# A change to a kernel

A Trainium2 kernel in Tile for eight cores. Each change is traced through the code before it is run; then its result is given, and at the end why.

## The inputs

From the reference program:

~~~python
D_MODEL = 1024
BATCH = 1
SEQ = 512
DEPTH = 1
HEAD_DIM = 64
A_HEADS = 8
A_WIDTH = A_HEADS * HEAD_DIM
DECAY_LORA = 64
ICLR_LORA = 64
GATE_LORA = 160
GN_EPS = 64e-5
B_HEADS = 8
B_WIDTH = B_HEADS * HEAD_DIM
MOBA_BLOCK = 256
MOBA_TOP_K = 3
MOBA_Q_CHUNK = 16
FFN_HIDDEN = ((8 * D_MODEL // 3 + 255) // 256) * 256
RMS_EPS = 1e-6
SHIFT_WIDTH = 3 * A_WIDTH + DECAY_LORA + ICLR_LORA + GATE_LORA
PROJ_WIDTH = SHIFT_WIDTH + 3 * B_WIDTH + 2 * D_MODEL
kernel_name = "hybrid_rwkv7_moba_gated_block"
_drawn_inputs = setup_float32
def setup_float32(seed: int = 0) -> dict:
    key = jax.random.key(0)
    ks = jax.random.split(key, 22)
    L = DEPTH
    f32 = jnp.float32
    def nrm(k, shape, scale):
        return jax.random.normal(k, shape, f32) * scale
    return {
        "x": nrm(ks[0], (BATCH, SEQ, D_MODEL), 1.0),
        "norm_mix_g": 1.0 + nrm(ks[1], (L, D_MODEL), 0.02),
        "w_in": nrm(ks[2], (L, D_MODEL, PROJ_WIDTH), D_MODEL ** -0.5),
        "mu_shift": jax.random.uniform(ks[3], (L, SHIFT_WIDTH), f32),
        "w0": jax.random.uniform(ks[4], (L, A_WIDTH), f32, -6.0, 0.0),
        "w_decay_up": nrm(ks[5], (L, DECAY_LORA, A_WIDTH), 0.5 * DECAY_LORA ** -0.5),
        "a0": nrm(ks[6], (L, A_WIDTH), 0.5),
        "w_iclr_up": nrm(ks[7], (L, ICLR_LORA, A_WIDTH), ICLR_LORA ** -0.5),
        "w_gate_up": nrm(ks[8], (L, GATE_LORA, A_WIDTH), GATE_LORA ** -0.5),
        "k_k": 0.85 + nrm(ks[9], (L, A_WIDTH), 0.05),
        "k_a": 1.0 + nrm(ks[10], (L, A_WIDTH), 0.05),
        "r_k": nrm(ks[11], (L, A_HEADS, HEAD_DIM), 0.1),
        "ln_x_w": 1.0 + nrm(ks[12], (L, A_WIDTH), 0.02),
        "ln_x_b": nrm(ks[13], (L, A_WIDTH), 0.02),
        "w_up_a": nrm(ks[14], (L, A_WIDTH, D_MODEL), A_WIDTH ** -0.5),
        "w_up_b": nrm(ks[15], (L, B_WIDTH, D_MODEL), B_WIDTH ** -0.5),
        "w_o": nrm(ks[16], (L, D_MODEL, D_MODEL), D_MODEL ** -0.5),
        "norm_ffn_g": 1.0 + nrm(ks[17], (L, D_MODEL), 0.02),
        "w_ffn_in": nrm(ks[18], (L, D_MODEL, 2 * FFN_HIDDEN), D_MODEL ** -0.5),
        "w_ffn_out": nrm(ks[19], (L, FFN_HIDDEN, D_MODEL), FFN_HIDDEN ** -0.5),
        "norm_final_g": 1.0 + nrm(ks[20], (D_MODEL,), 0.02),
    }
def setup_float32(seed=0):
    import zlib
    import numpy as np
    out = dict(_drawn_inputs(seed))
    spreads = {}
    factors = {'norm_mix_g': 3.801,
     'w_decay_up': 7.212,
     'k_k': 27.079,
     'k_a': 3.041,
     'ln_x_w': 61.998,
     'ln_x_b': 59.278,
     'norm_ffn_g': 11.659,
     'norm_final_g': 8.763}
    for name, (base, spread) in spreads.items():
        noise = np.random.default_rng([zlib.crc32(name.encode()), seed]).standard_normal(out[name].shape)
        drawn = base * np.exp(spread * noise) if base else spread * noise
        out[name] = __import__('jax').numpy.asarray(drawn.astype(out[name].dtype))
    for name, factor in factors.items():
        out[name] = (out[name] * factor).astype(out[name].dtype)
    return out
def setup_inputs():
    return {k: jnp.asarray(v).astype(jnp.bfloat16) for k, v in setup_float32(0).items()}
~~~

## The kernel

This version passes the check below. Parts that the changes do not touch are left out, as marked.

~~~python
import contextlib
import ml_dtypes
import numpy as np
import concourse.bass as bass
from concourse import mybir
BF = mybir.dt.bfloat16
F = mybir.dt.float32
ALU = mybir.AluOpType
ACT = mybir.ActivationFunctionType
KAPPA = 0.5 * float(np.exp(-0.5))
GROUPS = [list(range(8))]
def input_shard_spec():
    eight = ("core_a", "core_b", "hbm")
    spec = {"x": (None, eight, None), "w_ffn_out": (None, eight, None), "r_k": (None, eight, None)}
    for n in ("w0", "a0", "k_k", "k_a", "ln_x_w", "ln_x_b"):
        spec[n] = (None, eight)
    for n in ("w_decay_up", "w_iclr_up"):
        spec[n] = (None, None, eight)
    return spec
def _consts():
    p = np.arange(128)
    c = {}
    c["ident"] = np.eye(128)
    same = (p[:, None] // 64) == (p[None, :] // 64)
# ... lines 25 to 51 left out
def kernel(tc, ins, outs):
# ... lines 53 to 55 left out
    with contextlib.ExitStack() as st:
        sb = st.enter_context(tc.sbuf_pool(name="sb", bufs=1))
        pp = st.enter_context(tc.psum_pool(name="pp", bufs=1))
        cnt = [0]
        def S(shape, dt=BF, name=None, tag=None, bufs=1):
            cnt[0] += 1
            nm = f"{name or 's'}_{cnt[0]}"
            return sb.tile(shape, dt, name=nm, tag=tag or nm, bufs=bufs)
        BUFS = {"pj": 3, "ch": 4, "tp": 1}
        def PM(tag, shape=(128, 512), dt=F):
            cnt[0] += 1
            return pp.tile(list(shape), dt, name=f"{tag}_{cnt[0]}", tag=tag, bufs=BUFS[tag])
        sync, act, dve, pe, pool = nc.sync, nc.scalar, nc.vector, nc.tensor, nc.gpsimd
        mm = pe.matmul
        def load(dst, src, **kw):
            sync.dma_start(out=dst, in_=src, **kw)
        def colv(ap):
            return ap.rearrange("(p o) -> p o", o=1)
        xt = S([64, 1024], name="xt")
# ... lines 75 to 79 left out
        def C(k):
            o, n = ccol[k]
            return cst[:, o : o + n]
# ... lines 83 to 85 left out
        g2 = S([128, 8], name="g2")
        w_in = ins["w_in"][0].rearrange("(k p) c -> p k c", p=128)
        def cols(base, n=64):
            return w_in[:, :, bass.ds(pid * n + base, n)]
        wl = S([128, 8, 128], name="wl")
        load(wl[:], w_in[:, :, 1536:1664])
        wkr = S([128, 8, 128], name="wkr")
        load(wkr[:, :, 0:64], cols(512))
        load(wkr[:, :, 64:128], cols(0))
        prm = S([128, 12], name="prm")
        prf = S([128, 12], F, name="prf")
        pool.memset(prm[:], 0.0)
        mu = ins["mu_shift"][0]
        load(prm[0:64, 0:3], mu[0:1536].rearrange("(a h c) -> h c a", a=3, h=8)[bass.ds(pid, 1)].rearrange("h c a -> (h c) a"), allow_slow_non_contiguous=True)
        load(prm[:, 8:9], colv(mu[1536:1664]))
        for j, n in enumerate(("w0", "a0", "k_k", "k_a")):
            pool.dma_start(out=prm[0:64, 3 + j : 4 + j], in_=colv(ins[n][0]))
        wda = S([128, 64], name="wda")
        load(wda[0:64], ins["w_decay_up"][0])
        load(wda[64:128], ins["w_iclr_up"][0])
        man2 = tc.manual_schedule(engines={mybir.EngineType.PE, mybir.EngineType.Activation, mybir.EngineType.DVE, mybir.EngineType.Pool})
        man2.__enter__()
        dz = S([128, 512], name="dz")
        dve.memset(dz[:, 0:256], 0.0)
        pool.memset(dz[:, 256:512], 0.0)
        wm = PM("pj")
        def warm(n, cols_=512):
            for _ in range(n):
                mm(wm[:, 0:cols_], dz[:, 0:128], dz[:, 0:cols_], start=True, stop=True)
        warm(6)
        halfneg = S([128, 4], F, name="halfneg")
        pool.memset(halfneg[:], -0.5)
        KA = S([128, 512], name="KA")
        QA = S([128, 512], name="QA")
        mugd = S([128, 2], name="mugd")
        c21 = S([128, 2], F, name="c21")
        rmask = S([128, 256], BF, name="rmask")
        dve.memset(rmask[:], 1.0)
        dve.memset(rmask[:].rearrange("p (c t) -> p c t", t=64)[:, :, 0:1], 0.0)
        dve.memset(KA[64:128, :], 0.0)
        dve.memset(KA[64:65, :], 1.0)
        dve.memset(QA[64:128, :], 0.0)
        dve.memset(QA[96:98, :], 1.0)
        pool.memset(mugd[:], 0.0)
        pool.memset(c21[64:128, :], -0.5)
        Pt = [S([128, 4, 65], BF, name="Pt") for _ in range(2)]
        VB = [S([128, 2, 65], BF, name="VB") for _ in range(2)]
        for n in range(2):
            pool.memset(Pt[n][:, :, 0:1], 1.0)
            pool.memset(VB[n][:, :, 64:65], 1.0)
        hT = S([128, 9, 512], name="hT", tag="hT")
        dve.memset(hT[:, 0, :], 0.0)
        identf = S([128, 128], F, name="identf")
        pool.tensor_copy(identf[:], ident)
        onec = S([128, 1], name="onec")
        pool.memset(onec[:], 1.0)
        junk = S([64, 2, 512], BF, name="junk")
        ss1 = S([64, 2], F, name="ss1")
        act.activation(junk[:, 0, :], xt[:, 0:512], ACT.Square, scale=1.0 / 32, accum_out=ss1[:, 0:1])
        dve.scalar_tensor_tensor(junk[:, 1, :], xt[:, 512:1024], 1.0 / 1024, xt[:, 512:1024], ALU.mult, ALU.mult, accum_out=ss1[:, 1:2])
        ptx = PM("tp", (128, 8, 64), BF)
        for k in range(8):
            pe.transpose(ptx[:, k, :], xt[:, 128 * k : 128 * k + 128], ident[0:64, 0:64])
        ms1 = S([64, 1], F, name="ms1")
        dve.scalar_tensor_tensor(ms1[:], ss1[:, 1:2], 1e-6, ss1[:, 0:1], ALU.add, ALU.add)
        rs1 = S([64, 1], F, name="rs1")
        pool.tensor_tensor(rs1[:], ms1[:], halfneg[0:64, 0:1], ALU.pow)
        xg = S([128, 8, 64], F, name="xg")
        dve.tensor_tensor(xg[:], ptx[:], g1[:].unsqueeze(2).to_broadcast([128, 8, 64]), ALU.mult)
        xoT = S([128, 8, 64], name="xoT")
        act.copy(xoT[:], ptx[:])
        pbc = PM("ch", (128, 64))
        mm(pbc[:], rs1[:].to_broadcast([64, 128]), identf[0:64, 0:64])
        hTo = S([128, 8, 64], name="hTo")
        dve.tensor_tensor(hTo[:], xg[:], pbc[:].unsqueeze(1).to_broadcast([128, 8, 64]), ALU.mult)
        warm(11)
        def exchange(dst, src, **pat):
            with tc.collective(replica_groups=GROUPS, shared_outs=[dst], sems=1) as cc:
                (recv,) = cc.sems
                inc = cc.remote_dma_broadcast_einops(dst, src, remote_sem=recv, **pat)
                cc.wait_inc(recv, inc, acquire=[dst])
        exchange(hT[:, 1:9], hTo[:].rearrange("p k t -> p (k t)"), repeat="R p f -> S p R f")
        hTv = hT[:, 1:9].rearrange("p r (k t) -> p k r t", t=64)
        scr = S([1, 8], name="scr")
        pairf = S([128, 128], F, name="pairf")
        pa_ = np.arange(128)
        pairnp = ((pa_[:, None] % 32 == pa_[None, :] % 32) & (pa_[:, None] // 64 == pa_[None, :] // 64)).astype(np.float32)
        pdram = nc.inline_tensor(pairnp, name="pairs")
        load(scr[:], hTo[0:1, 0, 0:8])
        wvv = S([128, 8, 192], name="wvv")
        wvr = S([128, 8, 64], name="wvr")
        muv = S([128, 64], name="muv")
        wqk = S([128, 8, 128], name="wqk")
        load(wvr[:], cols(1024))
        load(muv[:], mu[bass.ds(pid * 64 + 1024, 64)].partition_broadcast(128))
        load(wvv[:, :, 64:128], cols(2848))
        lo = ccol["neg_qk"][0]
# ... lines 183 to 185 left out
        load(cst[:, lo:], cdram[:, lo:])
        hpv = S([128, 8], name="hpv")
        load(hpv[:], hT[:, bass.ds(pid, 1), :].rearrange("p o (k t) -> p (o k) t", t=64)[:, :, 63], allow_slow_non_contiguous=True)
        pos = np.arange(512)
        al = np.zeros((8, 2, 512), np.float32)
        for h in range(8):
            al[h, 0] = (pos % 256) * 2.0 ** -(h + 1)
            al[h, 1] = (pos // 256) * 256 * 2.0 ** -(h + 1)
        aldram = nc.inline_tensor(al.astype(ml_dtypes.bfloat16), name="alibi")
        load(KA[96:98, :], aldram[bass.ds(pid, 1)].rearrange("o r t -> (o r) t"))
        rkc = S([64, 1], name="rkc")
        load(rkc[:], colv(ins["r_k"][0].flatten()))
        lnw = S([128, 64], name="lnw")
        lnb = S([128, 64], name="lnb")
        load(lnw[:], ins["ln_x_w"][0].partition_broadcast(128))
        load(lnb[:], ins["ln_x_b"][0].partition_broadcast(128))
        wgd = S([128, 8, 160], name="wgd")
        load(wgd[:], w_in[:, :, 1664:1824])
        load(mugd[:, 0:1], colv(mu[1664:1792]))
        load(mugd[0:32, 1:2], colv(mu[1792:1824]))
        wgu = S([128, 512], name="wgu")
        wgu2 = S([32, 512], name="wgu2")
        load(wgu[:], ins["w_gate_up"][0][0:128])
        load(wgu2[:], ins["w_gate_up"][0][128:160])
        wgt = S([128, 8, 2, 128], name="wgt")
        for j in range(2):
            load(wgt[:, :, j, :], cols(3360 + 1024 * j, 128))
        wup = S([128, 8, 1024], name="wup", tag="wup")
        for r in range(0, 8, 2):
            for j, nm in enumerate(("w_up_a", "w_up_b")):
                load(wup[64 * j : 64 * j + 64, r : r + 2], ins[nm][0].rearrange("(r p) c -> p r c", p=64)[:, r : r + 2])
        load(g2[:], ins["norm_ffn_g"][0].rearrange("(k p) -> p k", p=128), allow_slow_non_contiguous=True)
        wo = S([128, 8, 1024], name="wo")
        for k in range(0, 8, 2):
            load(wo[:, k : k + 2], ins["w_o"][0].rearrange("(k p) c -> p k c", p=128)[:, k : k + 2])
# ... lines 221 to 230 left out
        for p_ in range(2):
            for h in range(2):
                o = 64 * p_ + 32 * h
                load(gf[o : o + 32, :], ins["norm_final_g"][512 * h : 512 * h + 512].partition_broadcast(32))
        dve.tensor_copy(prf[:], prm[:])
        dve.tensor_copy(prf[64:128, 3:6], prf[0:64, 3:6])
        dve.tensor_copy(prf[64:128, 1:2], prf[0:64, 0:1])
        om = S([128, 12], F, name="om")
        dve.tensor_scalar(om[:], prf[:], -1.0, 1.0, ALU.mult, ALU.add)
        hb = S([128, 2], F, name="hb")
        dve.tensor_scalar(hb[:], prf[:, 3:5], 0.5, None, ALU.mult)
        dve.tensor_scalar(c21[0:64, 0:1], prf[0:64, 6:7], 0.5, None, ALU.mult)
        dve.tensor_scalar(c21[0:64, 1:2], prf[0:64, 6:7], -0.5, 1.0, ALU.mult, ALU.add)
        pool.tensor_tensor(wvv[:, :, 128:192], wvr[:], muv[:].unsqueeze(1).to_broadcast([128, 8, 64]), ALU.mult)
        pool.tensor_tensor(wvv[:, :, 0:64], wvr[:], wvv[:, :, 128:192], ALU.subtract)
        def proj(ps, w, lohi=(0, 512)):
            r0, r1 = lohi[0] // 64, lohi[1] // 64
            for k in range(8):
                mm(ps[:].rearrange("p (r t) -> p r t", t=64), w[:, k, :], hTv[:, k, r0:r1], start=k == 0, stop=k == 7)
        HS = [(0, 0, 256), (1, 256, 512)]
        H_ = lambda shape, dt, nm: [S(shape, dt, name=nm) for _ in range(2)]
        wa, kr = H_([128, 256], BF, "wa"), H_([128, 256], BF, "kr")
        twd, thw, tha = H_([64, 256], BF, "twd"), H_([128, 256], F, "thw"), H_([128, 256], BF, "tha")
        cs, kkf, sq = H_([128, 256], F, "cs"), H_([128, 256], BF, "kkf"), H_([64, 256], BF, "sq")
        fac, kb, IP = H_([128, 256], BF, "fac"), H_([128, 256], BF, "kb"), H_([128, 256], BF, "IP")
        kn, KB, KBh = H_([128, 256], BF, "kn"), H_([128, 256], BF, "KB"), H_([128, 256], BF, "KBh")
        ssb, inv = H_([128, 2], F, "ssb"), H_([128, 2], F, "inv")
        AR = H_([128, 2, 2, 128], BF, "AR")
        DG = H_([64, 4, 64], BF, "DG")
        tsw, tsk = H_([128, 256], F, "tsw"), H_([128, 256], F, "tsk")
        psw, psk, psv, pwa, pss, pbk = ([None] * 2 for _ in range(6))
        c4 = lambda ap: ap.rearrange("p (c t) -> p c t", t=64)
        i4v = lambda ap: ap.rearrange("p (i c t) -> p i c t", i=2, c=2)
        P4 = lambda n: Pt[n][:].rearrange("p (i c) t -> p i c t", c=2)
        AR5 = lambda n: AR[n][:].rearrange("p i a (c t) -> p i a c t", c=2)
        def half(n):
            return (256 * n, 256 * n + 256)
        def projw(n):
            psw[n] = PM("pj", (128, 256))
            proj(psw[n], wl, half(n))
        def projk(n):
            psk[n] = PM("pj", (128, 256))
            proj(psk[n], wkr, half(n))
        def t_(dst, ps, j, n):
            act.activation(dst[n][:], ps[n][:], ACT.Copy, scale=om[:, j : j + 1])
        def sh_(o, t, ps, j, n):
            dve.scalar_tensor_tensor(o[n][:, 1:256], ps[n][:, 0:255], prf[:, j : j + 1], t[n][:, 1:256], ALU.mult, ALU.add)
            if n == 0:
                dve.tensor_copy(o[0][:, 0:1], t[0][:, 0:1])
            else:
                dve.scalar_tensor_tensor(o[1][:, 0:1], ps[0][:, 255:256], prf[:, j : j + 1], t[1][:, 0:1], ALU.mult, ALU.add)
        def twd_(n):
            act.activation(twd[n][:], wa[n][0:64, :], ACT.Tanh)
        def pwa_(n):
            pwa[n] = [PM("ch", (128, 256)) for _ in range(2)]
            for j, (lw, rh) in enumerate(((wda[0:64], twd[n][:]), (wda[64:128], wa[n][64:128, :]))):
                for o in (0, 64):
                    mm(pwa[n][j][o : o + 64, :], lw, rh, start=True, stop=True, skip_group_check=True)
        def th_(dst, n, j):
            act.activation(dst[n][:], pwa[n][j][:], ACT.Tanh, scale=0.5, bias=hb[:, j : j + 1])
        def sqa(n):
            act.activation(sq[n][:], kr[n][0:64], ACT.Square, scale=prf[0:64, 5:6])
        def kkl(n):
            dve.tensor_scalar(kkf[n][0:64], kr[n][0:64], prf[0:64, 5:6], None, ALU.mult)
        def kku(n):
            act.activation(kkf[n][64:128], kr[n][0:64], ACT.Copy, scale=prf[0:64, 5:6])
        def ssq_(n):
            pss[n] = PM("ch", (128, 2))
            for i in range(2):
                mm(pss[n][:, i : i + 1], sq[n][:, 128 * i : 128 * i + 128], onec[0:64, :], start=i == 0, stop=True, skip_group_check=True)
        def ssb_(n):
            dve.tensor_scalar(ssb[n][:], pss[n][:], 1e-24, None, ALU.max)
            pool.tensor_tensor(inv[n][:], ssb[n][:], halfneg[:, 0:2], ALU.pow)
        def plus1(n):
            dve.tensor_scalar(thw[n][:], thw[n][:], 1.0, None, ALU.add)
        def scan_(n):
            dve.tensor_tensor_scan(cs[n][:], rmask[:], thw[n][:], 0.0, ALU.mult, ALU.add)
        def fac_(n):
            pool.tensor_scalar(fac[n][:], tha[n][:], c21[:, 0:1], c21[:, 1:2], ALU.mult, ALU.add)
        def exps(n):
            act.activation(Pt[n][:, :, 1:65], c4(cs[n][:]), ACT.Exp, scale=-KAPPA)
            act.activation(IP[n][:], cs[n][:], ACT.Exp, scale=KAPPA)
        def bc_(n):
            pbk[n] = PM("ch", (128, 256))
            for i in range(2):
                mm(pbk[n][:, 128 * i : 128 * i + 128], inv[n][:, i : i + 1].to_broadcast([128, 128]), identf[:], start=i == 0, stop=True, skip_group_check=True)
        def knA(n):
            dve.tensor_tensor(kn[n][:], pbk[n][:], kkf[n][:], ALU.mult)
            dve.tensor_tensor(kb[n][0:64], kr[n][0:64], fac[n][0:64], ALU.mult)
        def knB(n):
            dve.tensor_tensor(kb[n][64:128], kn[n][64:128], fac[n][64:128], ALU.mult)
            dve.tensor_tensor(AR5(n)[:, :, 0], i4v(kn[n][:]), P4(n)[:, :, :, 0:64], ALU.mult)
            dve.tensor_tensor(KB[n][:], kb[n][:], IP[n][:], ALU.mult)
        Vp = H_([128, 2, 64], BF, "Vp")
        Vt = H_([128, 2, 64], BF, "Vt")
        hq = hT[:, 1:9].rearrange("p r (k t) -> p k r t", t=64)
        def projv(n, i, ks):
            if i == 0 and ks[0] == 0:
                psv[n] = PM("pj", (128, 2, 192))
            for k in ks:
                for h in range(2):
                    mm(psv[n][64 * h : 64 * h + 64, i, :], hq[:, k, 4 * n + 2 * i + h, :], wvv[:, k, :], start=(i == 0 and k == 0), stop=k == 7, skip_group_check=True)
        def vp_(n):
            act.copy(Vp[n][:], psv[n][:, :, 128:192])
        def vs_(n):
            for i in range(2):
                mm(psv[n][:, i, 0:64], C("shift"), Vp[n][:, i, :], start=False, stop=True, skip_group_check=True)
                if n or i:
                    prev = Vp[0][:, 1, :] if i == 0 else Vp[n][:, 0, :]
                    mm(psv[n][:, i, 0:64], C("carry"), prev, start=False, stop=True, skip_group_check=True)
        def vc_(n):
            act.copy(Vt[n][:], psv[n][:, :, 0:64])
            act.copy(VB[n][:, :, 0:64], psv[n][:, :, 64:128])
        psq = []
        def projq(ks):
            if ks[0] == 0:
                psq.append(PM("pj"))
            for k in ks:
                mm(psq[0][:].rearrange("p (r t) -> p r t", t=64), wqk[:, k, :], hTv[:, k], start=k == 0, stop=k == 7)
        R = lambda a_, b_: list(range(a_, b_))
        projw(0)
        t_(tsw, psw, 8, 0)
        sh_(wa, tsw, psw, 8, 0)
        projw(1)
        t_(tsw, psw, 8, 1)
        twd_(0)
        sh_(wa, tsw, psw, 8, 1)
        projk(0)
        pwa_(0)
        t_(tsk, psk, 1, 0)
        sh_(kr, tsk, psk, 1, 0)
        th_(thw, 0, 0)
        projk(1)
        twd_(1)
        pwa_(1)
        sqa(0)
        plus1(0)
        kkl(0)
        t_(tsk, psk, 1, 1)
        projv(0, 0, R(0, 4))
        ssq_(0)
        projv(0, 0, R(4, 8))
        sh_(kr, tsk, psk, 1, 1)
        th_(tha, 0, 1)
        ssb_(0)
        th_(thw, 1, 0)
        scan_(0)
        fac_(0)
        kku(0)
        sqa(1)
        projv(0, 1, R(0, 8))
        ssq_(1)
        bc_(0)
        kkl(1)
        plus1(1)
        ssb_(1)
        scan_(1)
        exps(0)
        th_(tha, 1, 1)
        fac_(1)
        projv(1, 0, R(0, 8))
        exps(1)
        knA(0)
        kku(1)
        vp_(0)
        bc_(1)
        knB(0)
        knA(1)
        L01, Lb, XX = [None] * 2, [None] * 2, [None] * 2
        MD, LE = H_([128, 2, 2, 64], BF, "MD"), H_([128, 2, 2, 64], BF, "LE")
        G, KBt = H_([128, 2, 128], BF, "G"), H_([128, 2, 128], BF, "KBt")
        lev = C("lev").rearrange("p (b s) -> p b s", b=4)
        mk = lambda k: C(k).unsqueeze(1).to_broadcast([128, 2, 128])
        pLs = [None] * 2
        def lmat(n):
            pL = pLs[n] = PM("ch", (128, 2, 2, 32))
            for a in range(2):
                for i in range(2):
                    for q in range(4):
                        ts = slice(32 * q, 32 * q + 32)
                        tok = slice(128 * i + 32 * q, 128 * i + 32 * q + 32)
                        x_, y_ = AR[n][64:128, i, 0, ts], KB[n][64:128, tok]
                        mm(pL[ts, a, i, :], x_ if a == 0 else y_, y_ if a == 0 else x_, start=(i == 0 and a == 0), stop=True, skip_group_check=True)
        def lmatv(n):
            pL = pLs[n]
            L01[n] = S([128, 2, 2, 32], name="L01")
            dve.tensor_tensor(L01[n][:], pL[:], C("lev01").rearrange("p (a s) -> p a s", a=2).unsqueeze(2).to_broadcast([128, 2, 2, 32]), ALU.mult)
            XX[n] = S([128, 2, 2, 32], name="XX")
            dve.tensor_tensor(XX[n][:].rearrange("p a i s -> p (a i) s"), L01[n][:].rearrange("p a i s -> p (a i) s"), C("i32").unsqueeze(1).to_broadcast([128, 4, 32]), ALU.add)
            Lb[n] = S([128, 4, 2, 32], name="Lb")
            dve.tensor_tensor(Lb[n][:], pL[:, 0].unsqueeze(1).to_broadcast([128, 4, 2, 32]), lev.unsqueeze(2).to_broadcast([128, 4, 2, 32]), ALU.mult)
        WTs = [None] * 2
        def lw(n, b):
            pW = PM("ch", (128, 2, 32))
            for i in range(2):
                for q in range(4):
                    ts = slice(32 * q, 32 * q + 32)
                    mm(pW[ts, i, :], Lb[n][ts, b, i, :], XX[n][ts, 1, i, :], start=i == 0, stop=True, tile_position=(32 * q, 32 * q), skip_group_check=True)
            WTs[n] = S([128, 2, 32], name="WT")
            act.copy(WTs[n][:], pW[:])
        def lx(n, b):
            WT = WTs[n]
            pX = PM("ch", (128, 2, 2, 32))
            for i in range(2):
                for q in range(4):
                    ts = slice(32 * q, 32 * q + 32)
                    mm(pX[ts, 0, i, :], WT[ts, i, :], XX[n][ts, 0, i, :], start=i == 0, stop=True, tile_position=(32 * q, 32 * q), skip_group_check=True)
                    mm(pX[ts, 1, i, :], XX[n][ts, 0, i, :], WT[ts, i, :], start=False, stop=True, tile_position=(32 * q, 32 * q), skip_group_check=True)
            XN = S([128, 2, 2, 32], name="XN")
            dve.tensor_tensor(XN[:], pX[:], XX[n][:], ALU.add)
            XX[n] = XN
        CK = [(slice(0, 64), 0), (slice(64, 128), 1)]
        def mats(n, hp):
            p_ = PM("ch", (128, 2, 2, 64))
            first = True
            for i in range(2):
                for cs_, c in CK:
                    tok = slice(128 * i + 64 * c, 128 * i + 64 * c + 64)
                    mm(p_[cs_, i], KB[n][hp : hp + 64, tok], AR[n][hp : hp + 64, i, :, cs_], start=i == 0, stop=True, skip_group_check=True)
            dst, m = (MD, "mMD") if hp == 0 else (LE, "mLE")
            dve.tensor_tensor(dst[n][:].rearrange("p i a t -> p i (a t)"), p_[:].rearrange("p i a t -> p i (a t)"), mk(m), ALU.mult)
        def aT_(n):
            p_ = PM("tp", (128, 2, 64), BF)
            for i in range(2):
                pe.transpose(p_[:, i, :], AR[n][0:64, i, 0, :], ident[0:64, 0:64])
            act.copy(G[n][:, :, 0:64], p_[:])
        def kbT_(n):
            p_ = PM("tp", (128, 2, 128), BF)
            for i in range(2):
                pe.transpose(p_[:, i, :], KBh[n][:, 128 * i : 128 * i + 128], ident)
            act.copy(KBt[n][:], p_[:])
        def mv_(n):
            p_ = PM("ch", (128, 2, 64))
            for i in range(2):
                for cs_, c in CK:
                    mm(p_[cs_, i, :], MD[n][cs_, i, 0, :], Vt[n][cs_, i, :], start=i == 0, stop=True, skip_group_check=True)
            act.copy(G[n][:, :, 64:128], p_[:])
        def scaleR(n, *hps):
            for hp in hps:
                pool.tensor_tensor(AR5(n)[hp : hp + 64, :, 1], i4v(kr[n][64:128, :]), P4(n)[64:128, :, :, 1:65], ALU.mult)
        def scaleP(n):
            pool.tensor_tensor(c4(KBh[n][:]), c4(KB[n][:]), Pt[n][:, :, 64:65].to_broadcast([128, 4, 64]), ALU.mult)
            pool.tensor_tensor(DG[n][:], ident[0:64, 0:64].unsqueeze(1).to_broadcast([64, 4, 64]), Pt[n][0:64, :, 64:65].to_broadcast([64, 4, 64]), ALU.mult)
        def applyX(n, rhs):
            pz = PM("ch", (128, 2, 128))
            for i in range(2):
                for q in range(4):
                    ts = slice(32 * q, 32 * q + 32)
                    mm(pz[ts, i, :], XX[n][ts, 1, i, :], rhs[ts, i, :], start=i == 0, stop=True, tile_position=(32 * q, 32 * q), skip_group_check=True)
            return pz
        Z0, G2, Z = H_([128, 2, 128], BF, "Z0"), H_([128, 2, 128], BF, "G2"), H_([128, 2, 128], BF, "Z")
        FT, H, GT = H_([64, 2, 2, 64], BF, "FT"), H_([64, 2, 2, 64], F, "H"), H_([64, 2, 128], BF, "GT")
        pY = [None] * 2
        def z0(n):
            pz = applyX(n, G[n])
            act.copy(Z0[n][:], pz[:])
        def g2_(n):
            pg = PM("ch", (128, 2, 128))
            for i in range(2):
                for cs_, c in CK:
                    mm(pg[cs_, i, :], LE[n][cs_, i, 0, :], Z0[n][cs_, i, :], start=i == 0, stop=True, skip_group_check=True)
            dve.tensor_tensor(G2[n][:], pg[:], G[n][:], ALU.add)
        def z1(n):
            pz = applyX(n, G2[n])
            act.copy(Z[n][:], pz[:])
        def trans(n):
            p2 = [PM("ch", (64, 2, 2, 64)) for _ in range(2)]
            for h in range(2):
                p_ = p2[h]
                rs = slice(64 * h, 64 * h + 64)
                for i in range(2):
                    mm(p_[:, 0, i, :], Z[n][rs, i, 0:64], KBt[n][rs, i, 64:128], start=i == 0, stop=True, skip_group_check=True)
                for i in range(2):
                    mm(p_[:, 1, i, :], KBt[n][rs, i, 64:128], Z[n][rs, i, 64:128], start=False, stop=False, skip_group_check=True)
                    mm(p_[:, 1, i, :], KBt[n][rs, i, 0:64], Vt[n][rs, i, :], start=False, stop=True, skip_group_check=True)
            for h in range(2):
                dve.tensor_tensor(FT[n][:, :, h, :], p2[h][:, 0], DG[n][:].rearrange("p (i h) t -> p i h t", h=2)[:, :, h, :], ALU.add)
                act.copy(H[n][:, :, h, :], p2[h][:, 1])
# ... lines 509 to 516 left out
        add = S([128, 4, 64], name="add")
        def step(c):
            n, i, h = c // 4, (c // 2) % 2, c % 2
            pS = PM("ch", (64, 64))
            mm(pS[:], FT[n][:, i, h, :], Sb[:, c, :])
            dve.tensor_tensor(Sb[:, c + 1, :], pS[:], H[n][:, i, h, :], ALU.add)
        def ybase(n):
            pY[n] = PM("ch", (128, 2, 64))
            for i in range(2):
                for cs_, c in CK:
                    mm(pY[n][cs_, i, :], LE[n][cs_, i, 1, :], Z[n][cs_, i, 64:128], start=i == 0, stop=False, skip_group_check=True)
                    mm(pY[n][cs_, i, :], MD[n][cs_, i, 1, :], Vt[n][cs_, i, :], start=False, stop=False, skip_group_check=True)
            pGT = [PM("ch", (64, 2, 64)) for _ in range(2)]
            for i in range(2):
                for cs_, c in CK:
                    mm(pGT[c][:, i, :], Z[n][cs_, i, 0:64], LE[n][cs_, i, 1, :], start=i == 0, stop=True, skip_group_check=True)
            for cs_, c in CK:
                dve.tensor_tensor(GT[n][:, :, cs_], pGT[c][:], AR[n][0:64, :, 1, cs_], ALU.add)
        def ychunk(c):
            n, i, h = c // 4, (c // 2) % 2, c % 2
            rs = slice(64 * h, 64 * h + 64)
            mm(pY[n][rs, i, :], GT[n][:, i, rs], Sb[:, c, :], start=False, stop=True, skip_group_check=True)
        def stats(n):
            sl = slice(2 * n, 2 * n + 2)
            for i in range(2):
                dve.bn_stats(st6[:, 2 * n + i, :], pY[n][:, i, :])
            for i in range(2):
                dve.bn_aggr(mv[:, 2 * n + i, :], st6[:, 2 * n + i, :])
            dve.tensor_scalar(ve[:, sl], mv[:, sl, 1], 64e-5, None, ALU.add)
            pool.tensor_tensor(rsd[:, sl], ve[:, sl], halfneg[:, 0:2], ALU.pow)
            for i in range(2):
                dve.scalar_tensor_tensor(yc[:, 2 * n + i, :], pY[n][:, i, :], mv[:, 2 * n + i, 0:1], lnw[:], ALU.subtract, ALU.mult)
        def yout(n):
            for i in (2 * n, 2 * n + 1):
                dve.scalar_tensor_tensor(yab[:, i, 0:64], yc[:, i, :], rsd[:, i : i + 1], add[:, i, :], ALU.mult, ALU.add)
        def ytr(n):
            pty = PM("tp" if n == 0 else "pj", (128, 2, 128), BF)
            for i in range(2):
                pe.transpose(pty[:, i, :], yab[:, 2 * n + i, :], ident)
            act.copy(yT[:, 256 * n : 256 * n + 256], pty[:].rearrange("p i t -> p (i t)"))
        rk = H_([64, 256], BF, "rk")
        bon = S([128, 4], F, name="bon")
        bv = S([128, 4, 64], F, name="bv")
        def bonus(n):
            pool.tensor_tensor(rk[n][:].rearrange("p (i t) -> p i t", i=2), AR[n][0:64, :, 1, :], KB[n][0:64].rearrange("p (i t) -> p i t", i=2), ALU.mult)
        def bonus2(n):
            pbn = PM("pj", (128, 2))
            for i in range(2):
                mm(pbn[:, i : i + 1], rk[n][:, 128 * i : 128 * i + 128], rkc[:], start=i == 0, stop=True, skip_group_check=True)
            act.copy(bon[:, 2 * n : 2 * n + 2], pbn[:])
            for i in range(2):
                ii = 2 * n + i
                act.activation(bv[:, ii, :], Vt[n][:, i, :], ACT.Copy, scale=bon[:, ii : ii + 1])
            pool.tensor_tensor(add[:, 2 * n : 2 * n + 2, :], bv[:, 2 * n : 2 * n + 2, :], lnb[:].unsqueeze(1).to_broadcast([128, 2, 64]), ALU.add)
        mx = S([128, 4], F, name="mx")
        mxb = S([128, 4], name="mxb")
        pex, av = [None] * 4, {}
        def qk_():
            act.activation(QA[0:64, :], psq[0][0:64, :], ACT.Copy, scale=0.125)
            act.copy(KA[0:64, :], psq[0][64:128, :])
        def score(i):
            n = 128 * (i + 1)
            pq = PM("pj", (128, n))
            mm(pq[:], QA[0:98, 128 * i : n], KA[0:98, 0:n], start=True, stop=False)
            mm(pq[:, 128 * i : n], ident, C("neg_qk"), start=False, stop=True)
            mxe = dve
            mxe.tensor_reduce(mx[:, i : i + 1], pq[:], mybir.AxisListType.X, ALU.max)
            mxe.tensor_scalar(mxb[:, i : i + 1], mx[:, i : i + 1], -1.0, None, ALU.mult)
        def maxrow():
            pmr = PM("pj")
            for i in range(4):
                mm(pmr[64:65, 128 * i : 128 * i + 128], mxb[:, i : i + 1], ident, start=i == 0, stop=True, skip_group_check=True)
            act.copy(QA[64:65, :], pmr[64:65, :])
        def att(j):
            n = 512 - 128 * j
            pk = PM("pj", (128, n))
            mm(pk[:], KA[0:98, 128 * j : 128 * j + 128], QA[0:98, 128 * j : 512], start=True, stop=False)
            mm(pk[:, 0:128], ident, C("neg_kq"), start=False, stop=True)
            pex[j] = S([128, n], name="pexp")
            act.activation(pex[j][:], pk[:], ACT.Exp)
        def pv(j):
            if j == 0:
                av["o"] = PM("pj", (128, 4, 65))
            for i in range(j, 4):
                mm(av["o"][:, i, :], pex[j][:, 128 * (i - j) : 128 * (i - j) + 128], VB[j // 2][:, j % 2, :], start=(i == 0 and j == 0), stop=i == j, skip_group_check=True)
            if j == 3:
                rec = S([128, 4], F, name="rec")
                dve.reciprocal(rec[:], av["o"][:, :, 64])
                dve.tensor_tensor(yab[:, :, 64:128], av["o"][:, :, 0:64], rec[:].unsqueeze(2).to_broadcast([128, 4, 64]), ALU.mult)
        sgT = S([128, 8, 2, 64], name="sgT")
        sgR = S([128, 8, 2, 64], name="sgR")
        pgt = {}
        def gate(j, ks):
            if ks[0] == 0:
                pgt[j] = PM("pj")
            for k in ks:
                mm(pgt[j][:].rearrange("p (r t) -> p r t", t=64), wgt[:, k, j, :], hTv[:, k], start=k == 0, stop=k == 7)
            if ks[-1] == 7:
                th = S([128, 512], name="gth", tag="gth", bufs=2)
                act.activation(th[:], pgt[j][:], ACT.Tanh, scale=0.5)
                pool.tensor_scalar(sgT[:, :, j, :], th[:].rearrange("p (s t) -> p s t", t=64), 0.5, 0.5, ALU.mult, ALU.add)
        def gate_x():
            exchange(sgR[:].rearrange("p r j t -> p r (j t)"), sgT[:].rearrange("p s j t -> p (s j t)"), rearrange="R p (S f) -> S p R f")
        gTo = S([64, 8, 64], name="gTo")
        sgd = S([128, 2, 64], name="sgd")
        def lora():
            pgd = PM("pj", (128, 2, 65))
            first = True
            for m, n in ((0, 128), (1, 32)):
                for k in range(8):
                    lw_ = wgd[:, k, 128 * m : 128 * m + n]
                    mm(pgd[0:n, m, 1:65], lw_, hTo[:, k, :], start=first, stop=k == 7, skip_group_check=True)
                    first = False
                    mm(pgd[0:n, m, 0:1], lw_, hpv[:, k : k + 1], start=False, stop=k == 7, skip_group_check=True)
            mgf = S([128, 2], F, name="mgf")
            omg = S([128, 2], F, name="omg")
            dve.tensor_copy(mgf[:], mugd[:])
            dve.tensor_scalar(omg[:], mugd[:], -1.0, 1.0, ALU.mult, ALU.add)
            for m, n in ((0, 128), (1, 32)):
                tg = S([128, 64], F, name="tg")
                sg_ = S([128, 64], F, name="sg_")
                th = S([128, 64], F, name="thg")
                act.activation(tg[0:n], pgd[0:n, m, 1:65], ACT.Copy, scale=omg[0:n, m : m + 1])
                dve.scalar_tensor_tensor(sg_[0:n], pgd[0:n, m, 0:64], mgf[0:n, m : m + 1], tg[0:n], ALU.mult, ALU.add)
                act.activation(th[0:n], sg_[0:n], ACT.Tanh, scale=0.5)
                dve.tensor_scalar(sgd[0:n, m, :], th[0:n], 0.5, 0.5, ALU.mult, ALU.add)
        def lora2():
            pg_ = PM("pj", (64, 8, 64))
            for r in range(8):
                mm(pg_[:, r, :], wgu[:, 64 * r : 64 * r + 64], sgd[:, 0, :], start=r == 0, stop=False, skip_group_check=True)
                mm(pg_[:, r, :], wgu2[:, 64 * r : 64 * r + 64], sgd[0:32, 1, :], start=False, stop=True, skip_group_check=True)
            act.copy(gTo[:], pg_[:])
        def hi(f, *a):
            with tc.high_priority():
                f(*a)
        def both(f, *a):
            for n in range(2):
                hi(f, n, *a)
        gl = [(j, k) for j in range(2) for k in range(8)]
        def G_(n):
            for _ in range(n):
                j, k = gl.pop(0)
                gate(j, R(k, k + 1))
        def Wz(n):
            j = 0 if gl[0][0] == 0 else 1
            for _ in range(n):
                mm(pgt[j][:], dz[:, 0:128], dz[:], start=False, stop=False, skip_group_check=True)
        lmat(0)
        knB(1)
        lmatv(0)
        projv(1, 1, R(0, 8))
        lmat(1)
        lmatv(1)
        vs_(0)
        vc_(0)
        scaleR(0, 0)
        vp_(1)
        scaleR(1, 0)
        lw(0, 0)
        scaleR(0, 64)
        scaleR(1, 64)
        vs_(1)
        projq(R(0, 3))
        lx(0, 0)
        vc_(1)
        projq(R(3, 5))
        scaleP(0)
        lw(0, 1)
        lw(1, 0)
        projq(R(5, 8))
        scaleP(1)
        lx(0, 1)
        lx(1, 0)
        qk_()
        mats(0, 0)
        G_(2)
        aT_(0)
        mats(1, 0)
        lw(0, 2)
        lw(1, 1)
        G_(2)
        aT_(1)
        score(0)
        bonus(0)
        lx(0, 2)
        lx(1, 1)
        mv_(0)
        score(1)
        mats(0, 64)
        G_(1)
        lw(0, 3)
        lw(1, 2)
        score(2)
        bonus(1)
        mv_(1)
        kbT_(0)
        lx(0, 3)
        lx(1, 2)
        mats(1, 64)
        kbT_(1)
        score(3)
        z0(0)
        lw(1, 3)
        G_(3)
        g2_(0)
        lx(1, 3)
        maxrow()
        G_(2)
        z1(0)
        z0(1)
        att(0)
        trans(0)
        g2_(1)
        G_(1)
        dve.tensor_copy(Sb[:, 1, :], H[0][:, 0, 0, :])
        step(1)
        att(1)
        z1(1)
        ybase(0)
        step(2)
        trans(1)
        step(3)
        ychunk(1)
        G_(1)
        ychunk(2)
        ybase(1)
        step(4)
        ychunk(3)
        stats(0)
        att(2)
        bonus2(0)
        step(5)
        att(3)
        step(6)
        yout(0)
        ychunk(4)
        ychunk(5)
        pv(0)
        ychunk(6)
        ychunk(7)
        pv(1)
        bonus2(1)
        stats(1)
        pv(2)
        pv(3)
        ytr(0)
        G_(2)
        yout(1)
        lora()
        ytr(1)
        G_(2)
        gate_x()
        lora2()
        man2.__exit__(None, None, None)
        warm2 = dz
        yR = S([128, 8, 64], name="yR")
        exchange(yR[:], yT[:], rearrange="R p (S f) -> S p R f")
        dve.tensor_tensor(yR[0:64], yR[0:64], gTo[:], ALU.mult)
        pu = [PM("pj", (128, 8, 64)) for _ in range(2)]
        mixT = S([128, 8, 64], name="mixT")
        for q in range(2):
            ds_ = slice(4 * q, 4 * q + 4)
            for dt in range(4 * q, 4 * q + 4):
                for r in range(8):
                    for j in range(2):
                        js = slice(64 * j, 64 * j + 64)
                        mm(pu[j][:, dt, :], wup[js, r, 128 * dt : 128 * dt + 128], yR[js, r, :], start=(dt == 0 and r == 0), stop=r == 7, skip_group_check=True)
            m1 = S([128, 4, 64], F, name="m1")
            m2 = S([128, 4, 64], F, name="m2")
            dve.tensor_tensor(m1[:], pu[0][:, ds_], sgR[:, ds_, 0, :], ALU.mult)
            dve.tensor_tensor(m2[:], pu[1][:, ds_], sgR[:, ds_, 1, :], ALU.mult)
            dve.tensor_tensor(mixT[:, ds_], m1[:], m2[:], ALU.add)
        po = PM("ch", (128, 8, 64))
        for k in range(8):
            for dt in range(8):
                mm(po[:, dt, :], wo[:, k, 128 * dt : 128 * dt + 128], mixT[:, k, :], start=(k == 0 and dt == 0), stop=k == 7, skip_group_check=True)
        x1T = S([128, 8, 64], F, name="x1T")
        x1g = S([128, 8, 64], F, name="x1g")
        sq1 = S([128, 8, 64], name="sq1")
        pq1 = PM("ch", (64, 1))
        for q in range(2):
            ds_ = slice(4 * q, 4 * q + 4)
            dve.tensor_tensor(x1T[:, ds_], po[:, ds_], xoT[:, ds_], ALU.add)
            act.activation(sq1[:, ds_], x1T[:, ds_], ACT.Square, scale=1.0 / 32)
            for dt in range(4 * q, 4 * q + 4):
                mm(pq1[:], sq1[:, dt, :], onec[:], start=dt == 0, stop=dt == 7)
        dve.tensor_tensor(x1g[:], x1T[:], g2[:].unsqueeze(2).to_broadcast([128, 8, 64]), ALU.mult)
        ms2 = S([64, 1], F, name="ms2")
        dve.tensor_scalar(ms2[:], pq1[:], 1e-6, None, ALU.add)
        rs2 = S([64, 1], F, name="rs2")
        pool.tensor_tensor(rs2[:], ms2[:], halfneg[0:64, 0:1], ALU.pow)
        pb2 = PM("ch", (128, 64))
        mm(pb2[:], rs2[:].to_broadcast([64, 128]), identf[0:64, 0:64])
# ... lines 810 to 815 left out
        TG = ("pj", "ch", "pj", "ch", "pj", "ch")
# ... lines 817 to 890 left out
~~~

## The check

Each version is built for the chip and then run in the instruction-level simulator with its race detector on. The run must end, and the outputs must be finite and agree with the reference within bounds. A version can fail by a data race, a semaphore race, a deadlock, NaN or inf, wrong values, a read of memory that it has not written, or a refusal by the build. The simulator fills memory that was never written with NaN and refuses most reads of bytes that still belong to an earlier tile. Tile gives a tile its slot at its first write; tiles of one tag take their slots in the order in which the code first writes them, while other ready work may be reordered; a deadlock over slots is found when the kernel is built.

## Change 1, to the kernel above

~~~diff
--- before.py
+++ after.py
@@ -103,6 +103,8 @@
         wda = S([128, 64], name="wda")
         load(wda[0:64], ins["w_decay_up"][0])
         load(wda[64:128], ins["w_iclr_up"][0])
+        wgd = S([128, 8, 160], name="wgd")
+        load(wgd[:], w_in[:, :, 1664:1824])
         man2 = tc.manual_schedule(engines={mybir.EngineType.PE, mybir.EngineType.Activation, mybir.EngineType.DVE, mybir.EngineType.Pool})
         man2.__enter__()
         dz = S([128, 512], name="dz")
@@ -158,7 +160,11 @@
         mm(pbc[:], rs1[:].to_broadcast([64, 128]), identf[0:64, 0:64])
         hTo = S([128, 8, 64], name="hTo")
         dve.tensor_tensor(hTo[:], xg[:], pbc[:].unsqueeze(1).to_broadcast([128, 8, 64]), ALU.mult)
-        warm(11)
+        pgd = PM("tp", (128, 2, 65))
+        for m, n in ((0, 128), (1, 32)):
+            for k in range(8):
+                mm(pgd[0:n, m, 1:65], wgd[:, k, 128 * m : 128 * m + n], hTo[:, k, :], start=(m == 0 and k == 0), stop=k == 7, skip_group_check=True)
+        warm(8)
         def exchange(dst, src, **pat):
             with tc.collective(replica_groups=GROUPS, shared_outs=[dst], sems=1) as cc:
                 (recv,) = cc.sems
@@ -199,8 +205,6 @@
         lnb = S([128, 64], name="lnb")
         load(lnw[:], ins["ln_x_w"][0].partition_broadcast(128))
         load(lnb[:], ins["ln_x_b"][0].partition_broadcast(128))
-        wgd = S([128, 8, 160], name="wgd")
-        load(wgd[:], w_in[:, :, 1664:1824])
         load(mugd[:, 0:1], colv(mu[1664:1792]))
         load(mugd[0:32, 1:2], colv(mu[1792:1824]))
         wgu = S([128, 512], name="wgu")
@@ -294,6 +298,8 @@
             dve.tensor_scalar(kkf[n][0:64], kr[n][0:64], prf[0:64, 5:6], None, ALU.mult)
         def kku(n):
             act.activation(kkf[n][64:128], kr[n][0:64], ACT.Copy, scale=prf[0:64, 5:6])
+        def kup(n):
+            pool.tensor_scalar(kkf[n][64:128], kr[n][0:64], prf[0:64, 5:6], None, ALU.mult)
         def ssq_(n):
             pss[n] = PM("ch", (128, 2))
             for i in range(2):
@@ -348,11 +354,13 @@
             for k in ks:
                 mm(psq[0][:].rearrange("p (r t) -> p r t", t=64), wqk[:, k, :], hTv[:, k], start=k == 0, stop=k == 7)
         R = lambda a_, b_: list(range(a_, b_))
+        def td_(dst, ps, j, n):
+            dve.tensor_scalar(dst[n][:], ps[n][:], om[:, j : j + 1], None, ALU.mult)
         projw(0)
         t_(tsw, psw, 8, 0)
         sh_(wa, tsw, psw, 8, 0)
         projw(1)
-        t_(tsw, psw, 8, 1)
+        td_(tsw, psw, 8, 1)
         twd_(0)
         sh_(wa, tsw, psw, 8, 1)
         projk(0)
@@ -360,37 +368,39 @@
         t_(tsk, psk, 1, 0)
         sh_(kr, tsk, psk, 1, 0)
         th_(thw, 0, 0)
+        twd_(1)
         projk(1)
-        twd_(1)
         pwa_(1)
+        plus1(0)
         sqa(0)
-        plus1(0)
+        kup(0)
         kkl(0)
-        t_(tsk, psk, 1, 1)
+        td_(tsk, psk, 1, 1)
+        th_(tha, 0, 1)
+        fac_(0)
         projv(0, 0, R(0, 4))
         ssq_(0)
         projv(0, 0, R(4, 8))
         sh_(kr, tsk, psk, 1, 1)
-        th_(tha, 0, 1)
         ssb_(0)
         th_(thw, 1, 0)
         scan_(0)
-        fac_(0)
-        kku(0)
         sqa(1)
-        projv(0, 1, R(0, 8))
-        ssq_(1)
-        bc_(0)
+        projv(0, 1, R(0, 4))
         kkl(1)
         plus1(1)
+        th_(tha, 1, 1)
+        exps(0)
+        ssq_(1)
+        projv(0, 1, R(4, 6))
+        bc_(0)
         ssb_(1)
         scan_(1)
-        exps(0)
-        th_(tha, 1, 1)
         fac_(1)
+        projv(0, 1, R(6, 8))
         projv(1, 0, R(0, 8))
+        knA(0)
         exps(1)
-        knA(0)
         kku(1)
         vp_(0)
         bc_(1)
@@ -620,26 +630,25 @@
         gTo = S([64, 8, 64], name="gTo")
         sgd = S([128, 2, 64], name="sgd")
         def lora():
-            pgd = PM("pj", (128, 2, 65))
-            first = True
             for m, n in ((0, 128), (1, 32)):
                 for k in range(8):
-                    lw_ = wgd[:, k, 128 * m : 128 * m + n]
-                    mm(pgd[0:n, m, 1:65], lw_, hTo[:, k, :], start=first, stop=k == 7, skip_group_check=True)
-                    first = False
-                    mm(pgd[0:n, m, 0:1], lw_, hpv[:, k : k + 1], start=False, stop=k == 7, skip_group_check=True)
+                    mm(pgd[0:n, m, 0:1], wgd[:, k, 128 * m : 128 * m + n], hpv[:, k : k + 1], start=False, stop=k == 7, skip_group_check=True)
+        def lorav():
             mgf = S([128, 2], F, name="mgf")
             omg = S([128, 2], F, name="omg")
             dve.tensor_copy(mgf[:], mugd[:])
             dve.tensor_scalar(omg[:], mugd[:], -1.0, 1.0, ALU.mult, ALU.add)
+            tg = S([128, 2, 64], F, name="tg")
+            sg_ = S([128, 2, 64], F, name="sg_")
+            th = S([128, 2, 64], F, name="thg")
             for m, n in ((0, 128), (1, 32)):
-                tg = S([128, 64], F, name="tg")
-                sg_ = S([128, 64], F, name="sg_")
-                th = S([128, 64], F, name="thg")
-                act.activation(tg[0:n], pgd[0:n, m, 1:65], ACT.Copy, scale=omg[0:n, m : m + 1])
-                dve.scalar_tensor_tensor(sg_[0:n], pgd[0:n, m, 0:64], mgf[0:n, m : m + 1], tg[0:n], ALU.mult, ALU.add)
-                act.activation(th[0:n], sg_[0:n], ACT.Tanh, scale=0.5)
-                dve.tensor_scalar(sgd[0:n, m, :], th[0:n], 0.5, 0.5, ALU.mult, ALU.add)
+                act.activation(tg[0:n, m], pgd[0:n, m, 1:65], ACT.Copy, scale=omg[0:n, m : m + 1])
+            for m, n in ((0, 128), (1, 32)):
+                dve.scalar_tensor_tensor(sg_[0:n, m], pgd[0:n, m, 0:64], mgf[0:n, m : m + 1], tg[0:n, m], ALU.mult, ALU.add)
+            for m, n in ((0, 128), (1, 32)):
+                act.activation(th[0:n, m], sg_[0:n, m], ACT.Tanh, scale=0.5)
+            for m, n in ((0, 128), (1, 32)):
+                pool.tensor_scalar(sgd[0:n, m, :], th[0:n, m], 0.5, 0.5, ALU.mult, ALU.add)
         def lora2():
             pg_ = PM("pj", (64, 8, 64))
             for r in range(8):
@@ -675,97 +684,104 @@
         lw(0, 0)
         scaleR(0, 64)
         scaleR(1, 64)
+        projq(R(0, 1))
         vs_(1)
-        projq(R(0, 3))
+        projq(R(1, 2))
         lx(0, 0)
         vc_(1)
-        projq(R(3, 5))
+        projq(R(2, 4))
         scaleP(0)
         lw(0, 1)
         lw(1, 0)
-        projq(R(5, 8))
+        projq(R(4, 6))
         scaleP(1)
         lx(0, 1)
         lx(1, 0)
+        projq(R(6, 8))
+        mats(0, 0)
+        lw(0, 2)
+        lw(1, 1)
         qk_()
-        mats(0, 0)
-        G_(2)
         aT_(0)
         mats(1, 0)
-        lw(0, 2)
-        lw(1, 1)
-        G_(2)
-        aT_(1)
-        score(0)
-        bonus(0)
+        G_(1)
         lx(0, 2)
         lx(1, 1)
-        mv_(0)
-        score(1)
-        mats(0, 64)
-        G_(1)
+        aT_(1)
+        G_(1)
+        bonus(0)
         lw(0, 3)
         lw(1, 2)
-        score(2)
+        mv_(0)
+        G_(1)
+        mats(0, 64)
         bonus(1)
+        lx(0, 3)
+        lx(1, 2)
         mv_(1)
         kbT_(0)
-        lx(0, 3)
-        lx(1, 2)
         mats(1, 64)
-        kbT_(1)
-        score(3)
+        G_(1)
         z0(0)
         lw(1, 3)
-        G_(3)
+        score(0)
+        G_(1)
         g2_(0)
         lx(1, 3)
-        maxrow()
-        G_(2)
+        kbT_(1)
+        G_(1)
+        score(1)
         z1(0)
         z0(1)
-        att(0)
+        score(2)
+        G_(1)
         trans(0)
         g2_(1)
-        G_(1)
         dve.tensor_copy(Sb[:, 1, :], H[0][:, 0, 0, :])
+        score(3)
+        G_(1)
         step(1)
-        att(1)
         z1(1)
         ybase(0)
+        G_(1)
         step(2)
         trans(1)
+        maxrow()
         step(3)
         ychunk(1)
-        G_(1)
+        ybase(1)
+        G_(1)
+        step(4)
+        att(0)
         ychunk(2)
-        ybase(1)
-        step(4)
         ychunk(3)
+        G_(1)
+        step(5)
         stats(0)
+        att(1)
+        bonus2(0)
+        G_(1)
+        step(6)
         att(2)
-        bonus2(0)
-        step(5)
-        att(3)
-        step(6)
-        yout(0)
         ychunk(4)
         ychunk(5)
-        pv(0)
         ychunk(6)
         ychunk(7)
-        pv(1)
+        att(3)
         bonus2(1)
         stats(1)
+        pv(0)
+        pv(1)
         pv(2)
         pv(3)
+        yout(0)
         ytr(0)
-        G_(2)
+        lora()
+        G_(4)
         yout(1)
-        lora()
         ytr(1)
-        G_(2)
         gate_x()
+        lorav()
         lora2()
         man2.__exit__(None, None, None)
         warm2 = dz
~~~

### Trace

1. Hunks in order.
 - `wgd` and its load move ahead of `man2`, same shape.
 - `warm(11)` becomes sixteen matmuls into `pgd = PM("tp", (128, 2, 65))`, then `warm(8)`.
 - `kup` is added: Pool writes `kkf[n][64:128]`.
 - `td_` is added: DVE form of `t_`.
 - The projection phase is reordered: `kup(0)` replaces `kku(0)`, and `projv(0, 1, …)` is cut in three.
 - `lora` keeps only the column-0 matmuls. The vector part becomes `lorav`, with `tg`, `sg_`, `th` of two halves and a Pool `tensor_scalar`.
 - The main sequence is reordered: `projq`, `G_`, `score`, `att`, `pv`, `lora`, `lorav` change places.

2. Moved `wgd`. The load writes all 8×160 columns of every partition. Its first reader is now the `pgd` loop, later in the code, under the same name; Tile tracks the read after the write. It is one of the sync queue's loads, and the queue is not in the `engines={...}` set of `manual_schedule`. Size is unchanged, so no space sum arises. Closed.

3. `pgd` as an accumulation group. First trip m=0, k=0: `start` true, output `pgd[0:128, 0, 1:65]`. It clears the bits of the bank on all four quadrants. Middle trip m=0, k=4 adds. At m=1, k=0 `start` is false and columns 66..129 (65+1 to 65+64) on partitions 0–31 have clear bits, so the write overwrites; k=1..7 add. The Trainium skill's PSUM page states that a matmul without `first_mm` overwrites where the bit is clear and adds where it is set. Column 0 and column 65 stay clear until `lora`, whose k=0 overwrites and k=1..7 add. 130 fp32 is 520 bytes, within a 2 KiB bank. The values would be right, provided no other matmul clears that bank in between.

4. That proviso raises the question of who else uses tag `"tp"`. `BUFS = {"pj": 3, "ch": 4, "tp": 1}`: the tag has one slot, and 3+4+1 = 8 banks fills PSUM, so no spare exists. Users in order of first write:
 - `ptx`, transposed just before, last read by `dve.tensor_tensor(xg...)` and `act.copy(xoT[:], ptx[:])`, both earlier than the `pgd` loop in the code. So `pgd` gets the slot once these two finish. This first handover closes.
 - `pgd`, first written by the m=0, k=0 matmul.
 - `aT_(0)`: `p_ = PM("tp", (128, 2, 64), BF)`, then `aT_(1)`, `kbT_(0)`, `kbT_(1)`, and `ytr(0)` with `"tp" if n == 0 else "pj"`.
 The diff leaves `aT_`, `kbT_`, `ytr` and `BUFS` as they were.

5. When does `pgd` free the slot? Its accessors are the sixteen early matmuls, the sixteen of `lora()` (`mm(pgd[0:n, m, 0:1], ...)`), and in `lorav()` the ACT `tg` copies and the DVE `sg_` reads. The release depends on all accessors, so the last is `lorav`'s `scalar_tensor_tensor` for m=1. In the new sequence `lora()` comes after `ytr(0)`, and `lorav()` after `gate_x()`; `aT_(0)` comes right after `qk_()`, far ahead of both.

6. Could `lora` be taken ahead of `aT_(0)`? `lora` needs only `wgd` and `hpv`, so by data it could. But PE, Activation, DVE and Pool are under `tc.manual_schedule(...)`, entered before `dz` and left after `lora2()`, which keeps the written order on those engines. On PE, `aT_(0)`'s `pe.transpose(p_[:, 0, :], ...)` stands before every matmul of `lora`. The transpose needs the slot, the slot needs `lora`'s matmuls and `lorav`'s reads, and those matmuls stand behind the transpose. The cycle closes with one engine alone. ACT and DVE add to it: `act.copy(G[0]...)` stands before `lorav`'s ACT copies. In the earlier code `pgd` was a `"pj"` tile born and finished inside `lora()`, so its life never spanned a `"tp"` user.

7. Trips of that tag by number: request 1 `ptx` granted; request 2 `pgd` granted; request 3 `aT_(0)` waits on `pgd`; requests 4 to 7 wait behind it. There is no schedule that satisfies request 3 in the fixed order. A slot cycle of this kind is found at the build.

8. Other places: `kup`. Pool reads `kr[0][0:64]` and `prf`, all SBUF, so no PSUM operand. It writes `kkf[0][64:128]`, formerly written by `kku(0)`; the reader is `knA(0)`, later. `kku(1)` still writes the n=1 tile. `sh_(kr, ..., 0)` precedes. Closed.

9. `td_`: DVE reads `psw[1]` from PSUM, one PSUM tensor input, scalar pointer `om`, writes `tsw[1]`. Legal. `om` is written earlier on DVE.

10. `"ch"` slots in the projection phase, four in all: `pwa[0]` two, `pwa[1]` two. `ssq_(0)` waits for a slot; `th_(thw, 0, 0)` frees one and stands on ACT before. `ssq_(1)` uses the slot of `pwa[0][1]`, freed by `th_(tha, 0, 1)`, also earlier. `bc_(0)` uses one freed by `th_(thw, 1, 0)`. No cycle.

11. `projv(0, 1, R(0, 4))`, then R(4,6), R(6,8): `psv[0]` is made only at `i == 0 and ks[0] == 0`, so no second tile; k=7 is reached once, before `vp_(0)`. Closed.

12. Gate count. Twelve `G_(1)` and one `G_(4)` give 16, the length of `gl`. The eighth call, after `score(3)`, finishes j=0 and frees `pgt[0]`; the ninth makes `pgt[1]`. The last four end at (1,7), before `gate_x()`. All of `sgT` is written.

13. `"ch"` at `ybase(1)`: `pY[0]`, `pY[1]` and two `pGT` make four; `pGT` is freed by the two `GT` adds, so `step(4)` gets one. No cycle.

14. `lorav` operands: Pool `tensor_scalar` reads `th` in SBUF and writes `sgd`; partitions 32–127 of half 1 are neither written nor read, as `lora2` reads `sgd[0:32, 1, :]`. Legal.

15. Weighing. The left-out lines (509–516 among them) hold no change to the tag. The one fault is steps 4 to 7: `pgd` holds the only `"tp"` slot across `aT_`, `kbT_` and `ytr(0)` while its own last accesses stand behind them on PE. It occurs on every schedule, ahead of any value. The forecast is a deadlock over the slot, expected at the build.

Verdict before the run: it deadlocks (chance of passing: 3 in 100).

### Result

The version deadlocked.

~~~text
concourse.bass_interp.DeadlockException: Deadlock detected!
Tile tp_179_749 (needed by I-750, InstMatmult from kernel.py::465) is waiting for a slot of tag 'tp' of pool 'pp' (bufs=1); all of that tag's slots are held by tp_35_194.
If the tiles on a line above must be live at the same time, raise bufs= for their tag or give some of them another tag.
Core 0, ins I-751, InstMatmult from kernel.py::465 deadlocked waiting for instruction I-750, InstMatmult from kernel.py::465 to start in instruction I-751
Core 0, ins I-752, InstTensorCopy from kernel.py::466 deadlocked waiting for instruction I-750, InstMatmult from kernel.py::465 to complete in instruction I-752
Core 0, ins I-752, InstTensorCopy from kernel.py::466 deadlocked waiting for instruction I-751, InstMatmult from kernel.py::465 to complete in instruction I-752
Core 0, ins I-754, InstMatmult from kernel.py::459 deadlocked waiting for instruction I-751, InstMatmult from kernel.py::465 to start in instruction I-754
Core 0, ins I-755, InstMatmult from kernel.py::459 deadlocked waiting for instruction I-754, InstMatmult from kernel.py::459 to start in instruction I-755
Core 0, ins I-756, InstMatmult from kernel.py::459 deadlocked waiting for instruction I-755, InstMatmult from kernel.py::459 to start in instruction I-756
Core 0, ins I-757, InstMatmult from kernel.py::459 deadlocked waiting for instruction I-756, InstMatmult from concourse/kernel
~~~

## Trying a fix

Steps 4 to 7 found it: `tp_35_194` is `pgd`, holder of the sole `tp` slot; `tp_179_749` is the tile of `aT_(0)`, whose transpose is I-750, line 465. The message is cut at its end. The repair must end `pgd`'s life early: PSUM has no ninth bank.

~~~diff
--- before.py
+++ after.py
@@ -165,4 +165,7 @@
             for k in range(8):
                 mm(pgd[0:n, m, 1:65], wgd[:, k, 128 * m : 128 * m + n], hTo[:, k, :], start=(m == 0 and k == 0), stop=k == 7, skip_group_check=True)
+        gds = S([128, 2, 65], F, name="gds")
+        for m, n in ((0, 128), (1, 32)):
+            act.copy(gds[0:n, m, 1:65], pgd[0:n, m, 1:65])
         warm(8)
         def exchange(dst, src, **pat):
@@ -631,7 +634,10 @@
         sgd = S([128, 2, 64], name="sgd")
         def lora():
+            pg0 = PM("tp", (128, 2))
             for m, n in ((0, 128), (1, 32)):
                 for k in range(8):
-                    mm(pgd[0:n, m, 0:1], wgd[:, k, 128 * m : 128 * m + n], hpv[:, k : k + 1], start=False, stop=k == 7, skip_group_check=True)
+                    mm(pg0[0:n, m : m + 1], wgd[:, k, 128 * m : 128 * m + n], hpv[:, k : k + 1], start=(m == 0 and k == 0), stop=k == 7, skip_group_check=True)
+            for m, n in ((0, 128), (1, 32)):
+                dve.tensor_copy(gds[0:n, m, 0:1], pg0[0:n, m : m + 1])
         def lorav():
             mgf = S([128, 2], F, name="mgf")
@@ -641,13 +647,12 @@
             tg = S([128, 2, 64], F, name="tg")
             sg_ = S([128, 2, 64], F, name="sg_")
-            th = S([128, 2, 64], F, name="thg")
             for m, n in ((0, 128), (1, 32)):
-                act.activation(tg[0:n, m], pgd[0:n, m, 1:65], ACT.Copy, scale=omg[0:n, m : m + 1])
+                act.activation(tg[0:n, m], gds[0:n, m, 1:65], ACT.Copy, scale=omg[0:n, m : m + 1])
             for m, n in ((0, 128), (1, 32)):
-                dve.scalar_tensor_tensor(sg_[0:n, m], pgd[0:n, m, 0:64], mgf[0:n, m : m + 1], tg[0:n, m], ALU.mult, ALU.add)
+                dve.scalar_tensor_tensor(sg_[0:n, m], gds[0:n, m, 0:64], mgf[0:n, m : m + 1], tg[0:n, m], ALU.mult, ALU.add)
             for m, n in ((0, 128), (1, 32)):
-                act.activation(th[0:n, m], sg_[0:n, m], ACT.Tanh, scale=0.5)
+                act.activation(tg[0:n, m], sg_[0:n, m], ACT.Tanh, scale=0.5)
             for m, n in ((0, 128), (1, 32)):
-                pool.tensor_scalar(sgd[0:n, m, :], th[0:n, m], 0.5, 0.5, ALU.mult, ALU.add)
+                pool.tensor_scalar(sgd[0:n, m, :], tg[0:n, m], 0.5, 0.5, ALU.mult, ALU.add)
         def lora2():
             pg_ = PM("pj", (64, 8, 64))
~~~

`pgd` now ends with two ACT copies before `aT_(0)`; `pg0` follows `ytr(0)` in `tp` and ends inside `lora`. The fp32 copies keep every value, and only written partitions are read. `gds` adds 544 bytes per partition, 520 padded to a multiple of 32, while dropping `th` returns 512. Its first matmul clears all four quadrants, so column 1 starts clean. What remains is a second fault that the deadlock hid in the reordered sequence; recounting the `pj` and `ch` slots shows none. Chance of passing: 86 in 100.

The patched version passed the check.

The pass bears out the cause, and in the patched version the check found no second fault; that version was not run on a chip. The patch cures the fault for the check: the early matmuls stay and the late column has its own tile. It gives up the direct PSUM reads, for copies, and in `lora` the `tp` slot now waits for the copy of `ytr(0)`. Folding `th` into `tg` was not tested alone. The try says that the repair must end `pgd`'s life early, which is too strong: the lack of a ninth bank does not rule out dividing the eight banks among the tags in another way, or giving `pgd` another tag. Neither was tried.

## Why change 1 failed

A tile is released only after all its accessors, and `manual_schedule` keeps the written order on PE; the first rule comes from how Tile releases slots, the second is borne out by the message. Before the change `pgd` was a `"pj"` tile, first written and last read within `lora()`, while each `"tp"` tile was read out before the next was written, so one slot was enough.

On a chip. The build stops while the instructions are being ordered, so no program exists and nothing reaches a chip.

The trace in hindsight. The forecast was right. Steps 4 to 6 decided it, and they hold: one slot, the late accessors of `pgd`, and the transpose written ahead of them on PE.

Step 10 leaves out `pbc`, an earlier `"ch"` user freed by the `hTo` product, and the slot of `pss[0]`, freed by `ssb_(0)` before `bc_(0)`; neither omission takes a slot away, and its conclusion stands.

Recounted: 3+4+1 is 8 banks, twelve `G_(1)` plus `G_(4)` make 16, and `"tp"` has seven requests in the printed code of the failing version, eight in the patched version. Step 6 took in-order issue from the name `manual_schedule`; the message bears it out. The pass of the patched version agrees with steps 8 to 14, which found nothing else at fault.

To carry over. When a matmul group is started earlier but finished or read where it was before, list every later user of its PSUM tag between its first write and last read; with one slot, a single such user deadlocks if a later access of the group stands behind that user's first write, or behind work that depends on it, in a fixed engine order.
